# A change to a kernel

A Trainium2 kernel in raw Bass. Each change is traced through the code before it is run; then its result is given, and at the end why.

## The inputs

From the reference program:

~~~python
D_MODEL = 1024
BATCH = 1
SEQ = 128
DEPTH = 1
DEC_BATCH = 1
DEC_SEQ = 128
PAST_LEN = 128
GRID_W = 64
EPS = 1e-6
SSM_WIDTH = D_MODEL // 2
SSM_GROUP = 16
SSM_GROUPS = SSM_WIDTH // SSM_GROUP
SSM_STATE = 64
MLA_HEADS = 8
QK_NOPE = 64
QK_ROPE = 32
V_DIM = 64
Q_RANK = 384
KV_RANK = 256
MLA_WIDTH = MLA_HEADS * V_DIM
MIX_WIDTH = SSM_WIDTH + MLA_WIDTH
IN_WIDTH = SSM_WIDTH + Q_RANK + KV_RANK + QK_ROPE
IN_SPLITS = (SSM_WIDTH, SSM_WIDTH + Q_RANK, SSM_WIDTH + Q_RANK + KV_RANK)
ROPE_BASE = 10000.0
Q_BLOCK = 128
N_KEYS = 128
N_EXPERTS = N_KEYS * N_KEYS
PEER_HEADS = 8
PEER_TOPK = 16
KEY_DIM = 128
TOKEN_BLOCK = 128
kernel_name = "hymba_s5_mla_peer_prefix_dit"
F32 = jnp.float32
~~~

The reference program's inputs, by name, type and shape:

~~~text
x_prompt: float32 [1, 128, 1024]
x_sample: float32 [1, 128, 1024]
c: float32 [1, 1024]
cache_ckv: float32 [1, 1, 128, 256]
cache_krope: float32 [1, 1, 128, 32]
state_ssm: float32 [1, 1, 2, 2, 32, 64]
c_ctx: float32 [1024]
w_mod: float32 [1, 1024, 6144]
b_mod: float32 [1, 6144]
norm1: float32 [1, 1024]
w_in: float32 [1, 1024, 1184]
ssm_lam_re: float32 [1, 2, 32, 64]
ssm_lam_im: float32 [1, 2, 32, 64]
ssm_log_dt: float32 [1, 2, 32]
ssm_b_re: float32 [1, 2, 32, 64, 16]
ssm_b_im: float32 [1, 2, 32, 64, 16]
ssm_c_re: float32 [1, 2, 32, 16, 64]
ssm_c_im: float32 [1, 2, 32, 16, 64]
ssm_d: float32 [1, 512]
w_glu: float32 [1, 512, 512]
q_norm: float32 [1, 384]
w_uq: float32 [1, 384, 768]
kv_norm: float32 [1, 256]
w_uk: float32 [1, 256, 512]
w_uv: float32 [1, 256, 512]
w_out: float32 [1, 1024, 1024]
norm2: float32 [1, 1024]
w_query: float32 [1, 1024, 2048]
sub_keys: float32 [1, 8, 2, 128, 128]
u_table: float32 [1, 16384, 1024]
v_table: float32 [1, 16384, 1024]
final_norm: float32 [1024]
~~~

## The kernel

This version passes the check below. Parts that the changes do not touch are left out, as marked.

~~~python
import math
from contextlib import ExitStack
import numpy as np
import concourse.bass as bass
from concourse import mybir
F32 = mybir.dt.float32
U32 = mybir.dt.uint32
ALU = mybir.AluOpType
ACT = mybir.ActivationFunctionType
AX = mybir.AxisListType
P = 128
G = 2
D = 1024
KD = D // P
# ... lines 15 to 33 left out
NB = PICKS // BATCH
NU = G * NB
DEEP = 12
UNITS = 8
UP = PICKS * G // UNITS
PAGE = 2048
MAGIC = 12582912.0
INV_2PI = 1.0 / (2.0 * math.pi)
C1 = 6.28125
C2 = 2.0 * math.pi - C1
LOW = -3.0e38
TWO_PI = 6.283185
PAGES = [(f"mod0.{k}", (0, 1, 2, 3, 4, 5, 0, 1)[k]) for k in range(8)]
PAGES += [("in_u.0", 2), ("in_u.1", 3), ("qkv.0", 4), ("qkv.1", 5), ("qkv.2", 0), ("mod1.0", 1), ("uq", 6), ("ukv", 7)]
PAGES += [(f"mod1.{k}", 1 + k % 3) for k in range(1, 8)] + [("glu", 3), ("out0.1", 1)]
PAGES += [("mod2a.0", 15), ("out1.1", 14), ("out0.0", 2), ("mod2a.1", 8), ("out1.0", 13), ("mod2a.2", 9), ("mod2a.3", 15), ("query0.0", 8), ("query0.1", 9)]
PAGES += [(f"mod2b.{i}", (15, 3)[i % 2]) for i in range(4)]
PAGES += [("query1.0", 7), ("query1.1", 6), ("query2.0", 1), ("query2.1", 14), ("query3.0", 8), ("query3.1", 9)]
ORDER = {name: n for n, (name, _) in enumerate(PAGES)}
SCORED = [0, 0, 1, 2, 4, 5, 3, 6, 7]
SEARCH = {2: (52, 1), 3: (75, 2)} | {u: (32 * u - 30, 2) for u in range(4, 8)}
def row_plan():
    free = [LATE, 15, 3, 4, 5, 2, 13]
    arriving = {15: 0, 42: 15, 71: 6, 72: 7, 84: 1, 85: 14, 90: 8}
    rows, before, uses, queue = [], [], [], [(p, None) for p in free]
    count = {}
    for pick in range(PICKS * G):
        if pick in arriving:
            queue.insert(0, (arriving[pick], None))
        page_, prior = queue.pop(0)
        rows.append(page_)
        before.append(prior)
        count[page_] = count.get(page_, 0) + 1
        uses.append(count[page_])
        if pick - 2 in ADDED:
            queue.append((rows[pick - 2], pick - 2))
        if pick not in ADDED and (page_ != 15 or pick >= 42) and (page_ != LATE or pick == 0):
# ... lines 71 to 81 stand in the diff
             ("W_2_0", 4), ("W_2_1", 5), ("cq_0", 6), ("kv_0", 7), ("W_3_0", 2), ("W_3_1", 3), ("mq1", 3), ("K", 4)]
    five = [1, 2, 6, 7, 0]
    names = ["cqT_0", "ckvT_0", "q_0_0", "q_0_1", "k0", "v0", "qT_0_0", "qT_0_1", "kT_0_0", "kT_0_1", "s_0_0", "s_0_1"]
    order += [(n, five[i % 5]) for i, n in enumerate(names)]
    order += [("pT_0_0", 7), ("pT_0_1", 1), ("row_g1_0_0", 0), ("row_g1_0_1", 6), ("glu0", 4), ("at0", 2)]
    order += [("mix_0_0", 0), ("mix_0_1", 7), ("mq2a", 3), ("mcs", 1), ("mcc", 2), ("glu1", 6), ("cq_1", 4), ("kv_1", 5),
              ("h2T_0_0", 1), ("h2T_0_1", 2), ("mq2b", 3), ("qry_0_0a", 6), ("sc_0_0a", 7), ("qry_0_0b", 1), ("sc_0_0b", 2),
              ("hlast", 7), ("back_0_0", 6), ("back_0_1", 7), ("mix_1_0", 2), ("mix_1_1", 6)]
    four = [7, 4, 5, 3]
    names = ["cqT_1", "ckvT_1", "k1", "v1", "k2", "v2", "q_1_0", "q_1_1", "kT_1_0", "kT_1_1", "kT_2_0", "kT_2_1", "qry_0_1",
             "qT_1_0", "qT_1_1", "sc_0_1", "s_1_0", "s_1_1", "s_1_2", "s_1_3", "pT_1_0", "pT_1_1", "pT_1_2", "pT_1_3", "at1",
             "row_g1_1_0", "row_g1_1_1", "qry_0_2", "h2T_1_0", "sc_0_2", "h2T_1_1", "back_1_0", "back_1_1",
             "qry_1_0", "sc_1_0", "qry_1_1", "sc_1_1", "qry_0_3", "sc_0_3", "qry_1_2", "sc_1_2", "qry_1_3", "sc_1_3",
             "row_g2_0_0", "row_g2_0_1", "row_g2_1_0", "row_g2_1_1"]
    order += [(n, four[i % 4]) for i, n in enumerate(names)]
    order += [(f"acc_{g}_{h}", 2 * g + h) for g in range(G) for h in range(2)]
    plan, uses = {}, [0] * 8
    for name, bank in order:
        uses[bank] += 1
        plan[name] = (bank, uses[bank])
    return plan
VEC = {"sh1": 0, "sc1": 1, "g1": 2, "sh2": 3, "sc2": 4, "g2": 5}
CONSTS = [("ccol", KD * G), ("lam", 3 * DT), ("h0", 4 * DT), ("dcol", NC), ("n1col", KD), ("n2col", KD), ("qncol", 3), ("kvcol", 2),
          ("iota", TOPK), ("chunk", SL), ("ident", P), ("phase", P), ("rope", 2 * ROPE)]
def layer(nc, x_prompt, x_sample, consts_in, powers_in, w_mod01, w_mod2, b_mod, w_in_u, w_in_qkv, bmat, cmat,
          w_glu, w_uq, kv_norm, w_ukv, w_out, w_query, keys, uv_table,
          final_norm, cache_ckv, cache_krope,
          y_prompt, y_sample, new_ckv, new_krope, new_ssm):
    plan = bank_plan()
    ROW, ROW_BEFORE, ROW_USE = row_plan()
    with ExitStack() as ctx:
        def sb(name, shape, dt=F32):
            return ctx.enter_context(nc.sbuf_tensor(name, shape, dt))
        def sem(name):
            return ctx.enter_context(nc.semaphore(name))
# ... lines 117 to 125 left out
        yb = sb("yb", [P, 2048])
        x = sb("x", [P, G, D])
        h = sb("h", [P, G, D])
# ... lines 129 to 138 left out
        consts = sb("consts", [P, sum(n for _, n in CONSTS)])
# ... lines 140 to 165 left out
        dots, gel, wts = part(DEEP), part(DEEP), part(DEEP)
# ... lines 167 to 205 left out
        x0 = yb[:, 0:2048].rearrange("p (a r m) -> p a r m", a=DT, r=2)
        yT = yb[:, 0:1024].rearrange("p (c g t) -> p c g t", c=NC, g=G)
        th = yb[:, 1024:1536].rearrange("p (c t) -> p c t", c=NC)
        qryT = yb[:, 0:512].rearrange("p (i n) -> p i n", i=4)
        ckvT1 = yb[:, 1536:2048].rearrange("p (b k n) -> p b k n", b=2, k=2)
        hlT = late[0:2 * DT, 6016:6016 + P]
        us = h[:, 1, :].rearrange("p (s c n) -> p s c n", s=STEP, c=NC)
        ygh = h[:, 1, :].rearrange("p (g c t) -> p g c t", g=G, c=NC)
        kvb, ckv_out = h[:, 0, 0:KVR], h[:, 0, KVR:2 * KVR]
        kern = h[:, 0, 512:512 + NC * 112].rearrange("p (c n) -> p c n", c=NC)
        ysb = h[:, 0, 512:1024].rearrange("p (b j n) -> p b j n", b=2, j=4)
        rt = mem[:, 11 * PAGE:11 * PAGE + 512].rearrange("p (i a d) -> p i a d", i=2, a=HEADS)
        class Attention:
            def __init__(self, g):
                blocks = 1 + g
                self.b0, self.blocks = g, blocks
                k0, v0 = HEADS * QK, HEADS * QK * (1 + blocks)
                qt0 = 0 if g else v0 + 512
                kt0 = qt0 + HEADS * P
                tok = mem[:, TOK1:TOK1 + 3328] if g else late[:, 0:2048]
                self.qtok = tok[:, 0:k0].rearrange("p (a d) -> p a d", a=HEADS)
                self.ktok = tok[:, k0:v0].rearrange("p (b a d) -> p b a d", b=blocks, a=HEADS)
                self.vtok = tok[:, v0:v0 + 512 * blocks].rearrange("p (b n) -> p b n", b=blocks)
                self.probs = tok[:, 0:2048] if g else late[:, 0:HEADS * P]
                self.qT = late[:, qt0:kt0].rearrange("p (a n) -> p a n", a=HEADS)
                self.kT = late[:, kt0:kt0 + blocks * HEADS * P].rearrange("p (a b n) -> p a b n", a=HEADS, b=blocks)
                self.prT = late[:, kt0:kt0 + blocks * HEADS * P].rearrange("p (a n) -> p a n", n=P)
                c0 = 3072 if g else k0
                self.cqn = late[:, c0:c0 + QR]
                self.ckvn = late[:, c0 + QR:c0 + QR + blocks * KVR].rearrange("p (b n) -> p b n", b=blocks)
                self.cqT = cqT1[:, :].rearrange("p (k n) -> p k n", k=3) if g else late[:, qt0:qt0 + QR].rearrange("p (k n) -> p k n", k=3)
                self.ckvT = ckvT1 if g else late[:, qt0 + QR:qt0 + QR + KVR].rearrange("p (b k n) -> p b k n", b=1, k=2)
                self.per = 4 if g == 0 else 2
                self.banks = 2 + 2 * g
        att = [Attention(g) for g in range(G)]
# ... lines 241 to 246 stand in the diff
        s_sb = [late[:, 4096 + 512 * u:4608 + 512 * u] if u < 4 else late[:, 512 * (u - 4):512 * (u - 3)] for u in range(UNITS)]
        s2 = page(11)[:, 0:512].rearrange("p (i n) -> p i n", i=4)
        cand = page(11)[:, 512:1024].rearrange("p (a n) -> p a n", a=2)
        cand2 = page(11)[:, 1024:1536].rearrange("p (a n) -> p a n", a=2)
        hot = page(11)[:, 1024:2048]
        diag = page(12)[:, 0:DEEP * P].rearrange("p (k n) -> p k n", k=DEEP)
        root_diag = [diag[:, DEEP - 1, :], cqT1[:, 0:P]]
        def row_of(pick):
            return late[:, 0:PAGE] if ROW[pick] == LATE else page(ROW[pick])
        filled = [sem(f"bank{b}_filled") for b in range(8)]
        emptied = [sem(f"bank{b}_emptied") for b in range(8)]
        landed = {p: sem(f"page{p}_landed") for p in (0, 1, 2, 3, 4, 5, 6, 7, 8, 9, 13, 14, 15)}
        uq_tail_in = sem("uq_tail_in")
        mod_used = sem("mod_used")
        consts_here, powers_in_, x_in, b_in, c_in, brow_in, late_in = (
            sem(n) for n in ("consts_here", "powers_here", "x_in", "b_in", "c_in", "brow_in", "late_in"))
        kvb_in, keys_in, fn_in, cache_in = (sem(n) for n in ("kvb_in", "keys_in", "fn_in", "cache_in"))
        act_step, dve_step, pool_step, pool_set = sem("act_step"), sem("dve_step"), sem("pool_step"), sem("pool_set")
        silu_ready, dt_ready, lrp_ready, mag_ready, arg_ready, sine_ready, coef_used = (
            sem(n) for n in ("silu_ready", "dt_ready", "lrp_ready", "mag_ready", "arg_ready", "sine_ready", "coef_used"))
        angle_ready, tab_ready, xpow_ready, x0_ready, lag0_ready, ypow_ready = (
            sem(n) for n in ("angle_ready", "tab_ready", "xpow_ready", "x0_ready", "lag0_ready", "ypow_ready"))
        sqx_ready, rstdx_ready, xn_ready = sem("sqx_ready"), sem("rstdx_ready"), sem("xn_ready")
        cols_ready = sem("cols_ready")
        sqa_ready, rstda_ready, latent_ready, ckv_ready, krope_ready = (
            sem(n) for n in ("sqa_ready", "rstda_ready", "latent_ready", "ckv_ready", "krope_ready"))
        rad4_ready, dec_ready, bu_ready, bu_used, prod_ready, v_ready, g_ready, qd_ready, qp_ready, last_ready = (
            sem(n) for n in ("rad4_ready", "dec_ready", "bu_ready", "bu_used", "prod_ready", "v_ready", "g_ready",
# ... lines 275 to 280 stand in the diff
        q_ready, k_ready, nb_ready, exp_ready, rr_ready, probs_ready = (
            sem(n) for n in ("q_ready", "k_ready", "nb_ready", "exp_ready", "rr_ready", "probs_ready"))
        g1_ready, sq2_ready, rstd2_ready, h2_ready, g2_ready = (
            sem(n) for n in ("g1_ready", "sq2_ready", "rstd2_ready", "h2_ready", "g2_ready"))
        scores_ready, best_ready, gexp_ready, idx_ready, gates_ready = (
            sem(n) for n in ("scores_ready", "best_ready", "gexp_ready", "idx_ready", "gates_ready"))
        row_landed = {p: sem(f"row{p}_landed") for p in sorted(set(ROW))}
        dots_ready, gel_ready, wts_ready, diag_ready, row_free, row_added = (
            sem(n) for n in ("dots_ready", "gel_ready", "wts_ready", "diag_ready", "row_free", "row_added"))
        sqf_ready, rstdf_ready, y_out_ready, stored = sem("sqf_ready"), sem("rstdf_ready"), sem("y_out_ready"), sem("stored")
        ckv_stored, ssm_stored = sem("ckv_stored"), sem("ssm_stored")
        block = ctx.enter_context(nc.Block())
        def bank(name):
            return psum[:, plan[name][0], :]
        def wait_filled(eng, name):
            b, n = plan[name]
            eng.wait_ge(filled[b], n)
        def wait_emptied(eng, name):
            b, n = plan[name]
            eng.wait_ge(emptied[b], n)
        def empties(ins, name):
            ins.then_inc(emptied[plan[name][0]], 1)
        def page_at(name):
            return PAGES[ORDER[name]][1]
        def weight(name, cols, k):
            return page(page_at(name))[:, 0:k * cols].rearrange("p (k n) -> p k n", k=k)
        def view(u, k):
            return work[u][:, k, :].rearrange("p (a g n) -> p a g n", a=8, g=G)
        def table(u, s, lo, hi):
            return tabs[:, s, 8 * u:8 * u + 8, lo:hi].unsqueeze(2).to_broadcast([P, 8, G, hi - lo])
        def chunks(ap, d):
            return ap[:, :, ::-1] if d else ap
        MOD = [f"mod0.{k}" for k in range(8)] + [f"mod1.{k}" for k in range(8)] + [f"mod2{s}.{i}" for s in "ab" for i in range(4)]
        SRC = {f"mod{q}.{k}": w_mod01[q, k] for q in range(2) for k in range(KD)}
        SRC |= {f"mod2{s}.{i}": w_mod2["ab".index(s), i] for s in "ab" for i in range(4)}
# ... lines 316 to 324 left out
        def _(sp):
            def wait_used(name):
                if name in MOD:
                    sp.wait_ge(mod_used, MOD.index(name) + 1)
# ... lines 329 to 341 left out
            def kernel_windows(c):
                wait_emptied(sp, "K")
                for j in range(4):
                    rows = kern[32 * j:32 * j + 32, c, :]
                    windows = bass.AP(rows.tensor, rows.offset, [list(rows.ap[0]), [SP_, STEP], [1, STEP * SP_]])
# ... lines 347 to 396 left out
            sp.dma_start(fnb, final_norm.to_broadcast([P, D])).then_inc(fn_in, 16)
# ... lines 398 to 404 left out
        def _(pe):
# ... lines 406 to 412 left out
            def arrived(name):
                at_ = page_at(name)
                pe.wait_ge(landed[at_], 16 * sum(where == at_ for _, where in PAGES[:ORDER[name] + 1]))
# ... lines 416 to 440 left out
            def pair_step(s, i):
                name, j0 = f"mq2{s}", 2 * "ab".index(s)
# ... lines 443 to 717 left out
            def accumulate(pick):
# ... lines 719 to 723 left out
                for half in range(2):
                    mm = pe.matmul(bank(f"acc_{g}_{half}"), diag[:, pick % DEEP, :],
                                   row_of(pick)[:, D + 512 * half:D + 512 * half + 512], start=first, stop=last)
# ... lines 727 to 832 left out
            for pick in range(PICKS * G):
# ... lines 834 to 864 left out
                elif pick in (45, 46, 47, 48):
                    queries(0, 2, pick - 45)
                elif pick == 49:
                    normed_turned(1, 0)
                elif pick == 50:
                    scores(0, 2)
                elif pick == 51:
                    normed_turned(1, 1)
                elif pick in (53, 54):
                    turned_back(1, pick - 53)
                elif pick in (55, 56, 57, 58):
                    queries(1, 0, pick - 55)
                elif pick == 60:
                    scores(1, 0)
                elif pick in (61, 62, 63, 64):
                    queries(1, 1, pick - 61)
                elif pick == 66:
                    scores(1, 1)
                elif pick in (67, 68, 69, 70):
                    queries(0, 3, pick - 67)
                elif pick == 72:
                    scores(0, 3)
                elif pick in (73, 74, 75, 76):
                    queries(1, 2, pick - 73)
                elif pick == 78:
                    scores(1, 2)
                elif pick in (79, 80, 81, 82):
                    queries(1, 3, pick - 79)
                elif pick == 84:
                    scores(1, 3)
                elif pick in (104, 105, 106, 107):
# ... lines 896 to 902 stand in the diff
            n = [0]
            def step(ins):
                n[0] += 1
                ins.then_inc(act_step, 1)
                act.wait_ge(act_step, n[0])
            def evacuate(dst, src, name):
                wait_filled(act, name)
                empties(act.copy(dst, src), name)
            def decays(u):
                act.wait_ge(g_ready, 2 * (u - 1))
                for a in range(8):
                    act.activation(dec[:, u % 2, a, :], ones0[:, :], ACT.Copy, scale=rad4[:, 8 * u + a:8 * u + a + 1]).then_inc(dec_ready, 1)
            def hT_from(g, q):
                wait_filled(act, f"xT_{g}_{q}")
                act.wait_ge(cols_ready, 1)
                for i in range(4):
                    k = 4 * q + i
                    ins = act.activation(hT[:, k, P * g:P * g + P], bank(f"xT_{g}_{q}")[:, P * i:P * i + P], ACT.Identity,
                                         bias=bcol[:, g, k:k + 1], scale=acol[:, g, k:k + 1])
                    if i == 3:
                        empties(ins, f"xT_{g}_{q}")
            def weights_evac(c):
                for r in range(2):
                    evacuate(win[:, c, r, :, :], bank(f"W_{c}_{r}").rearrange("p (a n) -> p a n", a=8), f"W_{c}_{r}")
            def input_evac(c):
                evacuate(us[:, :, c, :], bank(f"u_{c}")[:, 0:256].rearrange("p (n s) -> p s n", s=STEP)[:, ::-1, :], f"u_{c}")
            def kernels_evac():
                act.wait_ge(x0_ready, 1)
                wait_filled(act, "K")
                empties(act.copy(kern, bank("K")[:, 0:NC * 112].rearrange("p (c n) -> p c n", c=NC)), "K")
            def latent_squares(g):
                for i, (name, width) in enumerate(((f"cq_{g}", QR), (f"kv_{g}", KVR))):
# ... lines 935 to 938 left out
            def latents_scaled(g):
# ... lines 940 to 943 left out
                empties(act.activation(a.cqn, bank(f"cq_{g}")[:, 0:QR], ACT.Copy, scale=rstd_a[:, 2 * g:2 * g + 1]), f"cq_{g}")
                empties(act.activation(a.ckvn[:, g, :], bank(f"kv_{g}")[:, 0:KVR], ACT.Copy,
                                       scale=rstd_a[:, 2 * g + 1:2 * g + 2]), f"kv_{g}")
# ... lines 947 to 949 left out
            def latents_evac(g):
                a = att[g]
                wait_filled(act, f"cqT_{g}")
                for k in range(3):
                    ins = act.activation(a.cqT[:, k, :], bank(f"cqT_{g}")[:, P * k:P * k + P], ACT.Copy, scale=qncol[:, k:k + 1])
# ... lines 955 to 960 left out
                for k in range(2):
                    ins = act.activation(a.ckvT[:, g, k, :], src[:, P * (2 * g + k):P * (2 * g + k) + P], ACT.Copy, scale=kvcol[:, k:k + 1])
# ... lines 963 to 987 left out
            def attention_exp(g, heads=(0, HEADS)):
# ... lines 989 to 991 left out
                for i in range(*heads):
                    q = i // a.per
                    ins = act.activation(a.probs[:, w * i:w * i + w], bank(f"s_{g}_{q}")[:, w * (i % a.per):w * (i % a.per) + w], ACT.Exp,
                                         bias=nb[:, i:i + 1], scale=SCALE, accum_out=rs[:, i:i + 1])
# ... lines 996 to 1005 left out
            def gate_evac(g):
# ... lines 1007 to 1009 left out
                empties(act.activation(th, bank(f"glu{g}").rearrange("p (c t) -> p c t", c=NC), ACT.Tanh, scale=0.5), f"glu{g}")
# ... lines 1011 to 1017 left out
            def root_spread(g):
                act.wait_ge(rstd2_ready, g + 1)
                act.activation(root_diag[g], ident, ACT.Copy, scale=rstd_2[:, g:g + 1]).then_inc(rootd_ready, 1)
            def normed_evac(g, q):
                wait_filled(act, f"h2T_{g}_{q}")
                act.wait_ge(cols2_ready, 1)
                for i in range(4):
                    k = 4 * q + i
                    ins = act.activation(hT[:, k, P * g:P * g + P], bank(f"h2T_{g}_{q}")[:, P * i:P * i + P], ACT.Identity,
                                         bias=bcol[:, g, k:k + 1], scale=acol[:, g, k:k + 1])
                    if i == 3:
                        empties(ins, f"h2T_{g}_{q}")
            def back_evac(g):
                for q in range(2):
                    evacuate(h[:, g, 512 * q:512 * q + 512], bank(f"back_{g}_{q}"), f"back_{g}_{q}")
                for q in range(2):
                    wait_emptied(act, f"back_{g}_{q}")
                act.sem_inc(h2_ready, 1)
            def query(g, n):
                evacuate(qryT, bank(f"qry_{g}_{n}").rearrange("p (i n) -> p i n", i=4), f"qry_{g}_{n}")
            def scored(g, n):
                evacuate(s_sb[4 * g + n], bank(f"sc_{g}_{n}"), f"sc_{g}_{n}")
                wait_emptied(act, f"sc_{g}_{n}")
                act.sem_inc(scores_ready, 1)
            def first_query(half):
                name, two = f"qry_0_0{'ab'[half]}", slice(2 * half, 2 * half + 2)
                evacuate(qryT[:, two, :], bank(name).rearrange("p (i n) -> p i n", i=4)[:, two, :], name)
            def first_scored(half):
                name, two = f"sc_0_0{'ab'[half]}", slice(256 * half, 256 * half + 256)
                evacuate(s_sb[0][:, two], bank(name)[:, two], name)
                wait_emptied(act, name)
                act.sem_inc(scores_ready, 1)
            def soft_exp(found, lo, n_):
                act.wait_ge(best_ready, found)
                cut_ = gate[:, lo:lo + n_]
                act.activation(cut_, cut_, ACT.Exp).then_inc(gexp_ready, 1)
            def weigh(pick):
                slot = pick % DEEP
                cut_ = slice(slot, slot + 1)
                act.wait_ge(dots_ready, pick + 1)
                act.activation(gel[:, cut_], dots[:, cut_], ACT.Gelu_apprx_tanh).then_inc(gel_ready, 1)
                act.wait_ge(gates_ready, pick // BATCH + 1)
                act.wait_ge(gel_ready, pick + 1)
                if pick - DEEP in ADDED:
                    act.wait_ge(row_added, added_rank(pick - DEEP))
                act.activation(wts[:, cut_], gel[:, cut_], ACT.Copy, scale=gate[:, pick:pick + 1]).then_inc(wts_ready, 1)
# ... lines 1064 to 1069 stand in the diff
            act.wait_ge(consts_here, 16)
            act.activation(dtv, ldt, ACT.Exp).then_inc(dt_ready, 1)
            act.wait_ge(lrp_ready, 1)
            step(act.activation(mag, mag, ACT.Exp))
            act.copy(rad4, mag[:, :, POWERS - 1]).then_inc(mag_ready, 1)
            act.wait_ge(pool_set, 2)
            act.activation(scol[:, :, 0:G], ccol, ACT.Silu).then_inc(silu_ready, 1)
            act.wait_ge(arg_ready, 1)
            act.activation(sang, sang, ACT.Sin, scale=TWO_PI)
            act.activation(cang, cang, ACT.Sin, scale=-TWO_PI, bias=half_pi[:, :]).then_inc(sine_ready, 1)
            act.wait_ge(x_in, 32)
            for g in range(G):
                act.activation(h[:, g, :], x[:, g, :], ACT.Square, accum_out=msx[:, g:g + 1]).then_inc(sqx_ready, 1)
            act.wait_ge(rstdx_ready, 1)
            for g in range(G):
                act.activation(h[:, g, :], x[:, g, :], ACT.Copy, scale=rstd[:, g:g + 1]).then_inc(xn_ready, 1)
            evacuate(modrow[:, 0, :], bank("mq0"), "mq0")
            hT_from(0, 1)
            hT_from(1, 1)
            weights_evac(0)
            weights_evac(1)
            act.wait_ge(c_in, 16)
            for r in range(2):
                act.activation(ypow[:, r, :, 0:6:5, :], cm[:, r, :, :].unsqueeze(2).to_broadcast([P, DT, 2, SP_]), ACT.Copy,
                               scale=1.0 - 2.0 * r).then_inc(lag0_ready, 1)
            act.wait_ge(angle_ready, 1)
            act.activation(tabs[:, 1, :, :], tabs[:, 1, :, :], ACT.Sin, scale=TWO_PI).then_inc(tab_ready, 1)
            input_evac(0)
            act.activation(tabs[:, 0, :, :], tabs[:, 0, :, :], ACT.Sin, scale=-TWO_PI, bias=half_pi[:, :]).then_inc(tab_ready, 1)
            input_evac(1)
            input_evac(2)
            input_evac(3)
# ... lines 1102 to 1136 left out
            act.activation(ygh.rearrange("p g c t -> p c g t"), yT, ACT.Copy, scale=0.5).then_inc(ygh_ready, 1)
# ... lines 1138 to 1234 left out
        def _(pool):
            n = [0]
            def step(ins):
                n[0] += 1
                ins.then_inc(pool_step, 1)
                pool.wait_ge(pool_step, n[0])
# ... lines 1241 to 1246 left out
            step(pool.tensor_tensor(pair_sel.rearrange("p (j g) -> p j g", j=2), ident[:, 0:64].rearrange("p (j c) -> p j c", j=2)[:, :, 0:G],
                                    ident[:, 64:128].rearrange("p (j c) -> p j c", j=2)[:, :, 0:G], ALU.add))
            step(pool.memset(ones0[:, :], 1.0))
            step(pool.memset(ones0[:, 0:SL + 1:SL], 0.0))
            step(pool.memset(yb[:, :], 0.0))
            def inverse_root(out, src, width, sem_, count, signal):
                pool.wait_ge(sem_, count)
                for lo, hi, w in width:
                    step(pool.tensor_scalar(src[:, lo:hi], src[:, lo:hi], 1.0 / w, EPS, ALU.mult, ALU.add))
                pool.tensor_tensor(out, src, half_neg[:, 0:src.shape[1]], ALU.pow).then_inc(signal, 1)
            inverse_root(rstd, msx, [(0, 2, D)], sqx_ready, 2, rstdx_ready)
# ... lines 1258 to 1274 left out
            def s5_sums(u):
# ... lines 1276 to 1283 left out
                for r, op in ((0, ALU.add), (1, ALU.subtract)):
# ... lines 1285 to 1287 left out
            def s5_turns(u):
# ... lines 1289 to 1291 left out
                for r in range(2):
                    pool.wait_ge(qp_ready, 2 * u + 2)
                    pool.tensor_tensor(view(u, r), view(u, r), view(u, 2 + r), ALU.add).then_inc(sum_ready, 1)
            def s5_last(u):
                pool.wait_ge(sum_ready, 2 * u + 2)
                hl = hlast.rearrange("p (d r c j) -> p d r c j", d=2, r=2, c=NC)
                for r in range(2):
                    pool.tensor_copy(hl[:, :, r, u, :], view(u, r)[:, :, 0, CHUNKS].rearrange("p (d j) -> p d j", d=2)).then_inc(last_ready, 1)
            def available(page_, pick):
                if page_ == 15:
                    if pick < 42:
                        pool.wait_ge(mod_used, MOD.index("mod2b.2") + 1)
                    else:
                        wait_filled(pool, "at1")
                elif page_ == LATE:
                    pool.wait_ge(sq2_ready, 1)
                elif page_ == 3:
                    pool.wait_ge(mod_used, MOD.index("mod2b.3") + 1)
                elif page_ in (4, 5):
                    pool.wait_ge(qkv_used, page_ - 3)
                elif page_ in (2, 13):
                    pool.wait_ge(out_used, 1 + (2, 13).index(page_))
                elif page_ == 0:
                    wait_filled(pool, "q_1_1")
                elif page_ in (6, 7):
                    wait_filled(pool, "qry_1_1")
                elif page_ in (1, 14):
                    wait_filled(pool, "qry_1_2")
                else:
                    wait_filled(pool, "qry_1_3")
            def gather(pick):
                if pick == 0:
                    pool.wait_ge(first_ready, 1)
                elif pick == 1 or pick % BATCH == 0:
# ... lines 1326 to 1337 stand in the diff
                    s5_sums(u + 1)
                if u == 1:
                    inverse_root(rstd_a[:, 0:2], ms_a[:, 0:2], [(0, 1, QR), (1, 2, KVR)], sqa_ready, 2, rstda_ready)
                if u == 2:
                    pool.wait_ge(latent_ready, 1)
                    pool.wait_ge(kvb_in, 16)
                    pool.tensor_tensor(ckv_out, att[0].ckvn[:, 0, :], kvb, ALU.mult).then_inc(ckv_ready, 1)
                s5_turns(u)
                s5_last(u)
            inverse_root(rstd_2[:, 0:1], ms_2[:, 0:1], [(0, 1, D)], sq2_ready, 1, rstd2_ready)
            for pick in range(PICKS * G):
                gather(pick)
                if pick == 4:
                    inverse_root(rstd_a[:, 2:4], ms_a[:, 2:4], [(0, 1, QR), (1, 2, KVR)], sqa_ready, 4, rstda_ready)
                if pick == 51:
                    inverse_root(rstd_2[:, 1:2], ms_2[:, 1:2], [(0, 1, D)], sq2_ready, 2, rstd2_ready)
                if pick == 4 * (NB + 8):
                    inverse_root(rstd_f[:, 0:1], ms_f[:, 0:1], [(0, 1, D)], sqf_ready, 1, rstdf_ready)
            inverse_root(rstd_f[:, 1:2], ms_f[:, 1:2], [(0, 1, D)], sqf_ready, 2, rstdf_ready)
        @block.vector
        def _(dve):
            n = [0]
            def step(ins):
                n[0] += 1
                ins.then_inc(dve_step, 1)
                dve.wait_ge(dve_step, n[0])
            def tt(out, a, b, op):
                step(dve.tensor_tensor(out, a, b, op))
            def by_power(v):
                return v.unsqueeze(2).to_broadcast([P, DT, POWERS])
            dve.wait_ge(consts_here, 16)
            dve.wait_ge(dt_ready, 1)
            tt(lr, lre, dtv, ALU.mult)
            dve.wait_ge(powers_in_, 16)
            dve.tensor_tensor(mag, powers, by_power(lr), ALU.mult).then_inc(lrp_ready, 1)
            tt(turns, lim, dtv, ALU.mult)
            step(dve.tensor_scalar(kturn, turns, INV_2PI, MAGIC, ALU.mult, ALU.add))
            step(dve.tensor_scalar(kturn, kturn, MAGIC, None, ALU.subtract))
            step(dve.scalar_tensor_tensor(turns, kturn, -C1, turns, ALU.mult, ALU.add))
            step(dve.scalar_tensor_tensor(turns, kturn, -C2, turns, ALU.mult, ALU.add))
            step(dve.tensor_scalar(turns, turns, INV_2PI, None, ALU.mult))
            def wrap(s, c, ready):
                step(dve.tensor_scalar(c, s, MAGIC, MAGIC, ALU.add, ALU.subtract))
                tt(s, s, c, ALU.subtract)
                dve.scalar_tensor_tensor(c, s, -1.0, s, ALU.mult, ALU.max).then_inc(ready, 1)
# ... lines 1383 to 1386 left out
            tt(t0, t0, t1, ALU.add)
# ... lines 1388 to 1392 left out
            step(dve.tensor_scalar(am1, cang[:, :, 8], -1.0, None, ALU.add))
            tt(t0, am1, lre, ALU.mult)
            tt(t1, sang[:, :, 8], lim, ALU.mult)
            tt(t0, t0, t1, ALU.add)
# ... lines 1397 to 1409 left out
            tt(cim, cim, ct, ALU.add)
# ... lines 1411 to 1419 left out
            for r, op in ((0, ALU.subtract), (1, ALU.add)):
# ... lines 1421 to 1430 left out
            step(dve.tensor_scalar(c_, s_, MAGIC, MAGIC, ALU.add, ALU.subtract))
            wait_filled(dve, "mcol")
            mc = bank("mcol").rearrange("p (q j c) -> p c q j", q=4, j=4)
            for half in range(2):
                ks = slice(4 * half, 4 * half + 4)
                step(dve.scalar_tensor_tensor(acol[:, :, ks], mc[:, 0:G, :, 2 + half], 1.0,
                                              n1col[:, ks].unsqueeze(1).to_broadcast([P, G, 4]), ALU.add, ALU.mult))
# ... lines 1438 to 1441 left out
            for g in range(G):
                for k in range(4):
                    ins = dve.tensor_scalar(hT[:, k, P * g:P * g + P], bank(f"xT_{g}_0")[:, P * k:P * k + P],
                                            acol[:, g, k:k + 1], bcol[:, g, k:k + 1], ALU.mult, ALU.add)
# ... lines 1446 to 1470 left out
            def s5_scans(u):
# ... lines 1472 to 1475 left out
                for r in range(2):
                    dve.wait_ge(v_ready, 2 * u + r + 1)
                    dve.tensor_tensor_scan(work[u][:, 2 * r + 1, :], dec[:, u % 2, :, :].rearrange("p a n -> p (a n)"),
                                           work[u][:, 2 * r, :], 0.0, ALU.mult, ALU.add).then_inc(g_ready, 1)
# ... lines 1480 to 1486 left out
            def skip(c):
                dve.wait_ge(ysh_ready, c + 1)
                for g in range(G):
                    ins = dve.scalar_tensor_tensor(yT[:, c, g, :].rearrange("p (n s) -> p n s", s=STEP),
                                                   us[:, ::-1, c, CHUNKS * g:CHUNKS * g + CHUNKS].rearrange("p s n -> p n s"), dcol[:, c:c + 1],
                                                   psum[:, 4 + c % 2, 256 + P * g:256 + P * g + P].rearrange("p (n s) -> p n s", s=STEP),
                                                   ALU.mult, ALU.add)
                ins.then_inc(y_read, 1)
            def gated(g):
                dve.wait_ge(ygh_ready, 1)
                wait_emptied(dve, f"glu{g}")
                dve.scalar_tensor_tensor(ygh[:, 1, :, :] if g else mixT[:, 0:4, 0:P], th, 1.0, ygh[:, g, :, :],
                                         ALU.add, ALU.mult).then_inc(ssm_ready, 1)
# ... lines 1500 to 1518 left out
            def residual(g, half):
                name, cut_ = f"mix_{g}_{half}", slice(512 * half, 512 * half + 512)
                dve.wait_ge(g1_ready, 2 * g + 2)
                wait_filled(dve, name)
                empties(dve.tensor_tensor(tmpB[g][:, cut_], bank(name), g1b[g][:, cut_], ALU.mult), name)
                wait_emptied(dve, name)
                tt(x[:, g, cut_], x[:, g, cut_], tmpB[g][:, cut_], ALU.add)
            def norm_columns():
# ... lines 1527 to 1530 left out
                for half in range(2):
                    ks = slice(4 * half, 4 * half + 4)
                    step(dve.tensor_copy(bcol[:, :, ks], sc[:, 0:G, :, 2 + half]))
                    step(dve.scalar_tensor_tensor(acol[:, :, ks], sc[:, 0:G, :, half], 1.0, bcol[:, :, ks], ALU.add, ALU.add))
# ... lines 1535 to 1539 left out
            def normed_first():
                wait_filled(dve, "h2T_0_0")
                for k in range(4):
                    ins = dve.tensor_scalar(hT[:, k, 0:P], bank("h2T_0_0")[:, P * k:P * k + P], acol[:, 0, k:k + 1], bcol[:, 0, k:k + 1],
                                            ALU.mult, ALU.add)
                    if k == 3:
                        empties(ins, "h2T_0_0")
            def square_sum(g):
                dve.tensor_tensor_reduce(out=tmpB[g], in0=x[:, g, :], in1=x[:, g, :], scale=1.0, scalar=0.0,
                                         op0=ALU.mult, op1=ALU.add, accum_out=ms_2[:, g:g + 1]).then_inc(sq2_ready, 1)
                dve.wait_ge(sq2_ready, g + 1)
            def rotary(dst, src, tmp, heads, tail):
# ... lines 1552 to 1558 left out
                tail(dve.tensor_tensor(dst, tmp[:, 0], tmp[:, 1], ALU.add))
# ... lines 1560 to 1565 left out
            def tables_first(u, heads):
                dve.wait_ge(scores_ready, heads[1] if u == 0 else SCORED.index(u) + 1)
# ... lines 1568 to 1570 left out
            def tables_second(heads):
# ... lines 1572 to 1577 left out
                step(dve.tensor_tensor(cand[:, lo:hi].rearrange("p a (i j) -> p a i j", i=TOPK),
                                       pair[:, :, 0, :].unsqueeze(3).to_broadcast(wide),
                                       pair[:, :, 1, :].unsqueeze(2).to_broadcast(wide), ALU.add))
# ... lines 1581 to 1601 left out
            def top8(rows, spare, out_v, out_i, first_):
                for r, row in enumerate(rows):
                    last = dve.max(out_v[:, r, first_:first_ + 8], row)
                step(last)
                for r, row in enumerate(rows):
                    last = dve.max_index(out_i[:, r, first_:first_ + 8], out_v[:, r, first_:first_ + 8], row)
                    if first_ == 0:
                        last = dve.match_replace(spare[:, r, :], out_v[:, r, 0:8], row, LOW)
# ... lines 1610 to 1612 left out
            def number(u, heads=(0, 2), ranks=(0, TOPK)):
# ... lines 1614 to 1622 left out
                for a in range(lo, hi):
# ... lines 1624 to 1627 left out
                    step(dve.tensor_reduce(numbers[:, a, :, 0:m], spot, AX.X, ALU.add))
                ids = idx[:, UP * u:UP * u + UP].rearrange("p (a n) -> p a n", a=2)[:, lo:hi, first_:end]
                step(dve.scalar_tensor_tensor(ids, numbers[:, lo:hi, 0, 0:m], float(NKEYS), numbers[:, lo:hi, 1, 0:m], ALU.mult, ALU.add))
                dve.sem_inc(idx_ready, (hi - lo) * m // BATCH)
            def normalise(u, part_, heads=(0, 2)):
# ... lines 1633 to 1635 left out
                step(dve.tensor_reduce(ssum[:, 0:n_], g_, AX.X, ALU.add))
# ... lines 1637 to 1639 left out
            def product(pick):
                slot, row = pick % DEEP, row_of(pick)
# ... lines 1642 to 1644 left out
                dve.tensor_tensor_reduce(out=row[:, 0:D], in0=row[:, 0:D], in1=h[:, pick // PICKS, :],
                                         scale=1.0, scalar=0.0, op0=ALU.mult, op1=ALU.add,
                                         accum_out=dots[:, slot:slot + 1]).then_inc(dots_ready, 1)
            def add_row(pick):
                rank = added_rank(pick)
                dve.wait_ge(wts_ready, pick + 1)
                row = row_of(pick)[:, D:2 * D].rearrange("p (a n) -> p a n", a=2)
                weight_ = wts[:, pick % DEEP:pick % DEEP + 1]
                if rank == 1:
                    ins = dve.tensor_scalar(side, row, weight_, None, ALU.mult)
                else:
                    dve.wait_ge(row_added, rank - 1)
                    ins = dve.scalar_tensor_tensor(side, row, weight_, side, ALU.mult, ALU.add)
                ins.then_inc(row_added, 1)
            def add_experts(g):
                dve.wait_ge(g2_ready, 2 * g + 2)
                for half in range(2):
                    name, cut_ = f"acc_{g}_{half}", slice(512 * half, 512 * half + 512)
                    wait_filled(dve, name)
                    if g == 0:
                        dve.wait_ge(row_added, len(ADDED))
                        empties(dve.tensor_tensor(out2[:, cut_], bank(name), side[:, half, :], ALU.add), name)
                        wait_emptied(dve, name)
                        tt(out2[:, cut_], out2[:, cut_], g2b[:, g, cut_], ALU.mult)
                    else:
                        empties(dve.tensor_tensor(out2[:, cut_], bank(name), g2b[:, g, cut_], ALU.mult), name)
                        wait_emptied(dve, name)
                    tt(x[:, g, cut_], x[:, g, cut_], out2[:, cut_], ALU.add)
                dve.tensor_tensor_reduce(out=out2, in0=x[:, g, :], in1=x[:, g, :], scale=1.0, scalar=0.0,
                                         op0=ALU.mult, op1=ALU.add, accum_out=ms_f[:, g:g + 1]).then_inc(sqf_ready, 1)
# ... lines 1675 to 1682 left out
            s5_scans(0)
            s5_turns(0)
            s5_products(2)
            s5_scans(1)
            s5_turns(1)
            s5_scans(2)
            s5_products(3)
            s5_turns(2)
            s5_scans(3)
            s5_turns(3)
            skip(0)
            skip(1)
            softmax_max(0)
            skip(2)
            softmax_sum(0)
            probs_scaled(0)
            skip(3)
            gated(0)
            norm_columns()
            residual(0, 0)
            residual(0, 1)
            square_sum(0)
            gated(1)
            normed_first()
            tables_first(0, (0, 1))
            dve.scalar_tensor_tensor(first_idx, topi[:, 0, 0:1], float(NKEYS), topi[:, 1, 0:1], ALU.mult, ALU.add).then_inc(first_ready, 1)
            tables_second((0, 1))
            pairs_first((0, 1))
            number(0, (0, 1), (0, 8))
            pairs_second(0, (0, 1))
            number(0, (0, 1), (8, TOPK))
            normalise(0, 0, (0, 1))
            for pick in range(PICKS * G):
# ... lines 1716 to 1721 stand in the diff
                    dve.wait_ge(krope_ready, 2)
                    rotary(krope[:, 2:3, :], krope[:, 2:3, :], krt, 1, lambda ins: ins.then_inc(krope_ready, 1))
                elif pick in (5, 6, 7):
                    search(0, 2 + pick)
                elif pick == 9:
                    normalise(0, 1, (1, 2))
                elif pick == 11:
                    sample_queries()
                elif pick in (20, 21, 22, 23):
                    search(1, pick - 20)
                elif pick == 24:
                    softmax_max(1)
                elif pick == 25:
                    search(1, 4)
                elif pick == 26:
                    normalise(1, 2, (0, 1))
                elif pick in (27, 29, 31, 33, 35):
                    search(1, 5 + (pick - 27) // 2)
                elif pick == 30:
                    softmax_sum(1)
                    probs_scaled(1)
                elif pick == 38:
                    normalise(1, 3, (1, 2))
                elif pick == 42:
                    residual(1, 0)
                elif pick == 44:
                    residual(1, 1)
                    square_sum(1)
                elif pick == PICKS + 23:
                    add_experts(0)
                elif pick == PICKS + 51:
# ... lines 1753 to 1761 left out
def rope_tables(tokens=P, grid=64, base=10000.0):
    half = ROPE // 2
    inv = (1.0 / (np.float32(base) ** (np.arange(0, half, 2, dtype=np.float32) / np.float32(half)))).astype(np.float32)
    row = (np.arange(tokens) // grid).astype(np.float32)[:, None] * inv
    col = (np.arange(tokens) % grid).astype(np.float32)[:, None] * inv
    ang = np.concatenate([row, row, col, col], axis=-1)
# ... lines 1768 to 1798 left out
def kernel(**inputs):
# ... lines 1800 to 1835 left out
    outs = {"y_prompt": (P, D), "y_sample": (P, D), "new_ckv": (P, KVR), "new_krope": (P, ROPE), "new_ssm": (2 * 2 * TILES, P)}
# ... lines 1837 to 1841 left out
    return (r["y_prompt"].reshape(1, P, D), r["y_sample"].reshape(1, P, D), r["new_ckv"].reshape(1, 1, P, KVR),
            r["new_krope"].reshape(1, 1, P, ROPE), r["new_ssm"].reshape(1, 1, 2, 2, SG, SN))
~~~

## The check

Each version is built for the chip and then run in the instruction-level simulator with its race detector on. The run must end, and the outputs must be finite and agree with the reference within bounds. A version can fail by a data race, a semaphore race, a deadlock, NaN or inf, wrong values, a read of memory that it has not written, or a refusal by the build. The simulator fills memory that was never written with NaN and refuses most reads of bytes that still belong to an earlier tile. The race detector takes semaphore waits and drains, with what follows from them, as order. Queue order serves between TensorE's matmuls and transposes, except in the row-tile case below; on another engine it does not order a compute instruction's write after an earlier compute instruction's read, whatever the distance. It also counts as data races, when nothing orders them, two engines on one PSUM bank and 32-partition quadrant, reads included; two matmuls from different row tiles of one tiling mode into one bank and quadrant; and two Pool instructions in which different Q7 cores both read or both write the same 16 partitions, the cores being counted from each operand's start partition. A wait on an engine's compute instruction covers its earlier compute instructions. Most reads of SBUF or PSUM bytes last written under another tensor's name are refused, padding included.

## Change 1, to the kernel above

~~~diff
--- before.py
+++ after.py
@@ -71,11 +71,15 @@
             queue.append((page_, pick))
     return rows, before, uses
 ADDED = [2, 5, 9, 13] + list(range(41, 96, 4))
+BY_POOL = [3, 6, 10, 14, 18]
+FOLD = 24
 LATE = 16
 def summed_rank(pick):
-    return pick + 1 - added_rank(pick)
+    return pick + 1 - added_rank(pick) - pooled_rank(pick)
 def added_rank(pick):
     return sum(p <= pick for p in ADDED)
+def pooled_rank(pick):
+    return sum(p <= pick for p in BY_POOL)
 def bank_plan():
     order = [("mq0", 5), ("xT_0_0", 6), ("xT_0_1", 7), ("xT_1_0", 0), ("xT_1_1", 1), ("mcol", 4), ("W_0_0", 2), ("W_0_1", 3),
              ("W_1_0", 5), ("W_1_1", 4), ("u_0", 6), ("u_1", 7), ("u_2", 2), ("u_3", 3),
@@ -241,6 +245,7 @@
         g1b = [late[:, 0:1024], late[:, 3072:4096]]
         tmpB = [late[:, 1024:2048], yb[:, 512:1536]]
         side = modrow[:, 0:3:2, :]
+        pooled = yb[:, 512:1536]
         g2b = late[:, 2048:4096].rearrange("p (g n) -> p g n", g=G)
         fnb, out2 = late[:, 4096:5120], late[:, 5120:6144]
         keys_sb = page(10).rearrange("p (i n) -> p i n", i=HI)
@@ -275,6 +280,7 @@
                              "qd_ready", "qp_ready", "last_ready"))
         sum_ready, out_used, cols2_ready, rootd_ready = (sem(n) for n in ("sum_ready", "out_used", "cols2_ready", "rootd_ready"))
         qkv_used, first_ready = sem("qkv_used"), sem("first_ready")
+        row_scaled, row_pooled = sem("row_scaled"), sem("row_pooled")
         ut_in, toep_in = ([sem(f"{n}_in{c}") for c in range(NC)] for n in ("ut", "toep"))
         y_ready, ysb_ready, ysh_ready, y_read, yg_ready, ygh_ready, ssm_ready = (
             sem(n) for n in ("y_ready", "ysb_ready", "ysh_ready", "y_read", "yg_ready", "ygh_ready", "ssm_ready"))
@@ -896,7 +902,7 @@
                     if pick == 104:
                         wait_emptied(pe, "mq2b")
                     spread_row("g2", (pick - 104) // 2, pick % 2)
-                if pick not in ADDED:
+                if pick not in ADDED and pick not in BY_POOL:
                     accumulate(pick)
         @block.scalar
         def _(act):
@@ -1064,6 +1070,11 @@
                 if pick in ADDED:
                     return
                 act.wait_ge(wts_ready, pick + 1)
+                if pick in BY_POOL:
+                    rank = pooled_rank(pick)
+                    row = row_of(pick)[:, D:2 * D]
+                    act.activation(row if rank > 1 else pooled, row, ACT.Copy, scale=wts[:, cut_]).then_inc(row_scaled, 1)
+                    return
                 if pick >= DEEP and pick - DEEP not in ADDED:
                     act.wait_ge(row_free, summed_rank(pick - DEEP))
                 act.activation(diag[:, slot, :], ident, ACT.Copy, scale=wts[:, cut_]).then_inc(diag_ready, 1)
@@ -1326,12 +1337,21 @@
                     pool.wait_ge(idx_ready, pick // BATCH + 1)
                 if ROW_BEFORE[pick] is None:
                     available(ROW[pick], pick)
+                elif ROW_BEFORE[pick] in BY_POOL:
+                    add_scaled(ROW_BEFORE[pick])
                 elif ROW_BEFORE[pick] in ADDED:
                     pool.wait_ge(row_added, added_rank(ROW_BEFORE[pick]))
                 else:
                     pool.wait_ge(row_free, summed_rank(ROW_BEFORE[pick]))
                 pool.indirect_dma_start(row_of(pick), None, uv_table,
                                         bass.IndirectOffsetOnAxis(ap=idx[:, pick:pick + 1] if pick else first_idx, axis=0)).then_inc(row_landed[ROW[pick]], 16)
+            def add_scaled(pick):
+                rank = pooled_rank(pick)
+                pool.wait_ge(row_scaled, rank)
+                if rank > 1:
+                    pool.wait_ge(row_pooled, rank - 2)
+                    pool.tensor_tensor(pooled, row_of(pick)[:, D:2 * D], pooled, ALU.add).then_inc(row_pooled, 1)
+                    pool.wait_ge(row_pooled, rank - 1)
             s5_sums(0)
             for u in range(NC):
                 if u + 1 < NC:
@@ -1716,6 +1736,11 @@
                 product(pick)
                 if pick - 2 in ADDED:
                     add_row(pick - 2)
+                if pick == FOLD:
+                    dve.wait_ge(row_pooled, len(BY_POOL) - 1)
+                    dve.wait_ge(row_added, added_rank(FOLD))
+                    both = pooled.rearrange("p (a n) -> p a n", a=2)
+                    step(dve.tensor_tensor(side, side, both, ALU.add))
                 if pick in (1, 2):
                     search(0, 4 + pick)
                 elif pick == 4:
~~~

### Trace

Step 1. The hunks in order.
- Constants: `BY_POOL = [3, 6, 10, 14, 18]`, `FOLD = 24`; `summed_rank` also subtracts `pooled_rank`.
- `pooled = yb[:, 512:1536]`, the same bytes as `tmpB[1]`, half of `yT`, and all of `th`.
- Semaphores `row_scaled`, `row_pooled`.
- PE skips `accumulate` for the five picks.
- ACT `weigh`: scales row columns D:2D, into `pooled` for rank 1 and in place afterwards; no `diag`.
- Pool: `add_scaled` runs before a gather that reuses such a row.
- DVE: at pick 24, `side += pooled`.

Step 2. Row plan by hand, since it decides when each add runs. The queue starts LATE, 15, 3, 4, 5, 2, 13. Picks 0 to 7 take LATE, 15, 3, 4, 5, 2, 13, LATE. Page 3 returns at pick 4, page 2 at pick 7; page 15 and the second LATE do not return. Pick 8 takes page 4 (before 3), 9 page 3 (2), 10 page 5 (4), 11 page 13 (6), 12 page 2 (5), 13 page 4 (8), 14 page 5 (10). Pick 15 takes arriving page 0, 16 page 3 (9), 17 page 13 (11), 18 page 2 (12), 19 page 5 (14), 20 page 4 (13), 21 page 0 (15), 22 page 3 (16), 23 page 13 (17), 24 page 2 (18). The adds therefore run in gathers 8, 11, 14, 19, 24, ranks 1 to 5 in order. Each pooled pick is called exactly once.

Step 3. Does `FOLD` come too early or hang? `row_pooled` goes up for ranks 2 to 5 only: values 1, 2, 3, 4. DVE waits for `len(BY_POOL) - 1` = 4. The fourth increment belongs to gather(24), issued before its DMA, and `product(24)` consumes that row. Pool's path to it needs `row_scaled` 5 from `weigh(18)`, which needs `product(18)` and gates for 18, all before DVE's pick 24. `added_rank(24)` = 4, and `add_row(13)` ran at DVE pick 15. No printed cycle exists.

Step 4. First trip of the pool path, pick 3. ACT waits `wts_ready` 4, then reads page 4 columns D:2D. Has the row landed for ACT? Its earlier wait `dots_ready, pick + 1` follows `product(3)`, whose result needs the landed row; its landing wait is in lines left out. ACT writes `pooled`; `row_scaled` becomes 1. Pool in gather(8) waits for 1 and issues the DMA over page 4. The ACT read is complete, and DVE's product on columns 0:D is covered through `dots_ready`. Rank 1 performs no Pool add, which matches ACT's write to `pooled`.

Step 5. Rank 2, pick 6, page 13. ACT scales in place, `row_scaled` = 2. That wait covers the rank 1 write of `pooled`. `pool.wait_ge(row_pooled, 0)` passes at once. The add reads the row and `pooled`, writes `pooled`, and `wait_ge(row_pooled, 1)` holds the DMA. Rank 3 waits 3 and 1, then 2; rank 5 waits 5 and 3, then 4. Pool's read after its own write is thus behind a completion wait, which the Trainium skill's GPSIMD engine reference asks for between Q7 cores. Here the operands also start at partition 0, so each core keeps its own partitions.

Step 6. Who else touches yb columns 512 to 1535 while `pooled` lives? `yT` is read by ACT's `ygh` copy, which increments `ygh_ready`; `gated(1)` waits on it. `th` is written by `gate_evac(1)` and read by `gated(1)`. In DVE's order `gated(1)` precedes `product(3)`, and ACT's first `pooled` write follows `dots_ready` 4, so all those accesses are covered. `glu1`'s matmuls are covered through the filled bank that `gate_evac` evacuates. `qryT` is columns 0:512 and `ckvT1` is 1536:2048, both disjoint. `tmpB[1]` is next written by `residual(1, 0)` at DVE pick 42; the fold is inside `step(...)`, so its read is complete. Views in lines 167 to 205 are unseen.

Step 7. Is `wts[slot]` overwritten while ACT still reads it? Pick 15 writes slot 3, which pick 3's scaling read. Queue order would not serve. Before that write ACT waits `gel_ready` 16, incremented by an ACT instruction issued after pick 3's scaling, and that wait covers the earlier ones.

Step 8. `diag` slots. Pick 15 reuses slot 3: `summed_rank(3)` = 4 - 1 - 1 = 2, so it waits for picks 0 and 1 only. Is that too small? Pick 3 wrote no `diag`, so slot 3 has no earlier reader. Slot 10 (picks 10, 22), slot 2 (2, 14, 26) and slot 6 (6, 18, 30) likewise get their first `diag` write at 22, 26 and 30. Slot 11, aliased by `root_diag[0]`, is first written at 11 as before.

Step 9. Counts. `row_free` and `diag_ready` now skip five picks. The printed waits use `summed_rank`: pick 4 gives 5 - 1 - 1 = 3, namely 0, 1, 4. Gather(10) waits for 3, right. Gather(13), before 8: 9 - 2 - 2 = 5, namely 0, 1, 4, 7, 8, right. The waits inside `accumulate` (lines 719 to 723) are left out. `start` belongs at pick 0 and the group's end at 127, neither pooled.

Step 10. `side` after the fold. The printed values of `side` come from `add_row`; all four are finished at the fold by `row_added` 4. `add_row(41)` runs at pick 43, after the fold's own completion wait. `side` is [P, 2, 512] and `both` is [P, 2, 512]. All pooled picks are below 128, so they belong to g = 0, where `add_experts(0)` adds `side`. Each pick's weighted half row is counted once.

Step 11. Legality. Pool's `tensor_tensor` is fp32, SBUF only. ACT Copy with a `[P, 1]` scale resembles the passing `h` code, and in place a one-to-one elementwise overlay has no shifted overlap. DVE's inputs both start at partition 0. Rows come from `mem` pages 4, 13, 5, 5, 2, never `late`; `pooled` is written and read under `yb`. A rough tally of printed semaphores gives near 145 of the 256 on the core, of which some are reserved.

Step 12. Lost waits. Gather(8) no longer waits for PE at pick 3, but PE no longer reads that row. `late` columns used by pick 7 are still read by PE's `accumulate(7)`, and bank fills later in PE order cover that for evacuations.

Step 13. Weighing. No fault follows from printed lines. The riskiest new access is ACT's first write into `pooled` over `th` and `yT`, closed by `act.wait_ge(dots_ready, pick + 1)` behind `gated(1)`. The remaining risk lies in unseen users of yb or literal counts of `row_free`. The forecast is that the version should pass.

Verdict before the run: it passes the check (chance of passing: 84 in 100).

### Result

The version passed the check. It also gave the right result on a Trainium2 chip.

## Why change 1 passed

A near version deadlocked:

~~~text
DeadlockException: Deadlock detected!
simulate(): machine quiescent with 15 timeline(s) still parked — deadlock:
  Core 0: DVE waits for PL, PL waits for DVE.
  Core 0: DVE is stuck at I-6863 (TensorScalarPtr, kernel.py:1670): row_added (Sem234) is 3 and must be >= 4. PL I-5407 (TensorTensor, kernel.py:1345) would add 1, but comes 3 instructions after I-5403, where PL is stuck; 18 more instructions would add to it.
  Core 0: PL is stuck at I-5403 (RegisterMove, just before kernel.py:1339): row_added (Sem234) is 3 and must be >= 5. DVE I-6863 (TensorScalarPtr, kernel.py:1670) would add 1, but DVE is stuck at it; 18 more instructions would add to it.
[cut]
~~~

From that version to this one (the hunks that bear on the fault; 4 others are left out):

~~~diff
--- before.py
+++ after.py
@@ -66,16 +66,19 @@
         count[page_] = count.get(page_, 0) + 1
         uses.append(count[page_])
-        if pick - 2 in ADDED and pick - 2 not in BY_POOL:
+        if pick - 2 in ADDED:
             queue.append((rows[pick - 2], pick - 2))
-        if (pick not in ADDED or pick in BY_POOL) and (page_ != 15 or pick >= 42) and (page_ != LATE or pick == 0):
+        if pick not in ADDED and (page_ != 15 or pick >= 42) and (page_ != LATE or pick == 0):
             queue.append((page_, pick))
     return rows, before, uses
-BY_POOL = [3, 7, 11, 15, 19]
-ADDED = sorted([2, 5, 9, 13] + BY_POOL) + list(range(41, 96, 4))
+ADDED = [2, 5, 9, 13] + list(range(41, 96, 4))
+BY_POOL = [3, 6, 10, 14, 18]
+FOLD = 24
 LATE = 16
 def summed_rank(pick):
-    return pick + 1 - added_rank(pick)
+    return pick + 1 - added_rank(pick) - pooled_rank(pick)
 def added_rank(pick):
     return sum(p <= pick for p in ADDED)
+def pooled_rank(pick):
+    return sum(p <= pick for p in BY_POOL)
 def bank_plan():
     order = [("mq0", 5), ("xT_0_0", 6), ("xT_0_1", 7), ("xT_1_0", 0), ("xT_1_1", 1), ("mcol", 4), ("W_0_0", 2), ("W_0_1", 3),
@@ -1333,4 +1338,6 @@
                 if ROW_BEFORE[pick] is None:
                     available(ROW[pick], pick)
+                elif ROW_BEFORE[pick] in BY_POOL:
+                    add_scaled(ROW_BEFORE[pick])
                 elif ROW_BEFORE[pick] in ADDED:
                     pool.wait_ge(row_added, added_rank(ROW_BEFORE[pick]))
@@ -1340,8 +1347,10 @@
                                         bass.IndirectOffsetOnAxis(ap=idx[:, pick:pick + 1] if pick else first_idx, axis=0)).then_inc(row_landed[ROW[pick]], 16)
             def add_scaled(pick):
-                row = row_of(pick)[:, D:2 * D].rearrange("p (a n) -> p a n", a=2)
-                pool.wait_ge(row_scaled, BY_POOL.index(pick) + 1)
-                pool.wait_ge(row_added, added_rank(pick) - 1)
-                pool.tensor_tensor(side, row, side, ALU.add).then_inc(row_added, 1)
+                rank = pooled_rank(pick)
+                pool.wait_ge(row_scaled, rank)
+                if rank > 1:
+                    pool.wait_ge(row_pooled, rank - 2)
+                    pool.tensor_tensor(pooled, row_of(pick)[:, D:2 * D], pooled, ALU.add).then_inc(row_pooled, 1)
+                    pool.wait_ge(row_pooled, rank - 1)
             s5_sums(0)
             for u in range(NC):
@@ -1358,6 +1367,4 @@
             inverse_root(rstd_2[:, 0:1], ms_2[:, 0:1], [(0, 1, D)], sq2_ready, 1, rstd2_ready)
             for pick in range(PICKS * G):
-                if ROW_BEFORE[pick] in BY_POOL:
-                    add_scaled(ROW_BEFORE[pick])
                 gather(pick)
                 if pick == 4:
@@ -1728,6 +1735,11 @@
             for pick in range(PICKS * G):
                 product(pick)
-                if pick - 2 in ADDED and pick - 2 not in BY_POOL:
+                if pick - 2 in ADDED:
                     add_row(pick - 2)
+                if pick == FOLD:
+                    dve.wait_ge(row_pooled, len(BY_POOL) - 1)
+                    dve.wait_ge(row_added, added_rank(FOLD))
+                    both = pooled.rearrange("p (a n) -> p a n", a=2)
+                    step(dve.tensor_tensor(side, side, both, ALU.add))
                 if pick in (1, 2):
                     search(0, 4 + pick)
~~~

The decider is whether every sum that someone waits for is ever issued. `add_scaled(p)` runs only when a later gather has `p` as `ROW_BEFORE`, and for such a pick `row_plan` does not requeue a `LATE` row after pick 0: `(page_ != LATE or pick == 0)`.

In the near version pick 7 sat in `BY_POOL` and took `LATE`. Its add was therefore never issued, yet `added_rank` counted it as rank 4 of the one chain `row_added`. Picks 2, 3 and 5 bring the count to 3. DVE's `add_row(9)`, rank 5, waits for 4. Pool, likely at gather 16, which reuses pick 9's page 3, waits for 5. The message shows both values. The Pool `TensorTensor` I-5407 is likely pick 11's add for gather 17, not the missing one; it too first needs 5.

Here `BY_POOL = [3, 6, 10, 14, 18]` takes pages 4, 13, 5, 5, 2, reused at gathers 8, 11, 14, 19, 24. All five calls exist. Pool sums into `pooled` and counts on `row_pooled`, so DVE alone raises `row_added`. The fold's wait for `len(BY_POOL) - 1` = 4 is met inside gather 24, whose row `product(24)` needs first. The rule comes from the code and the message.

The trace in hindsight. The forecast was right. Step 2 decided it: the run of the row plan shows that the second `LATE` does not return and that each pooled pick is called exactly once. Step 3 then closes the fold's wait. Recounted pages, gathers, ranks and slots agree. The result settles, for the checker, the open points on left-out lines: the landing wait in step 4, unseen views of `yb` in step 6, and the counts inside `accumulate` in step 9. Step 12's cover for `late` after pick 7 rested partly on such lines too. The chip run gave the right result as well.

To carry over. When an operation is issued only on reuse of a buffer, run the allocation plan for every chosen item and confirm that each one is reused, before trusting a semaphore rank that counts it. Check too whether two engines share one strict chain of ranks whose order differs from their issue order.
